# A change to a kernel

A Trainium2 kernel in Tile. Each change is traced through the code before it is run; then its result is given, and at the end why.

## The inputs

From the reference program:

~~~python
D_MODEL = 2048
BATCH = 1
SEQ = 256
DEPTH = 2
HEAD_DIM = 128
GRID_W = 64
NA_HEADS = 8
NA_WIDTH = NA_HEADS * HEAD_DIM
NA_WIN_R = 8
NA_WIN_C = 16
WA_HEADS = 8
WA_KV_HEADS = 2
WA_WIDTH = WA_HEADS * HEAD_DIM
WA_KV_WIDTH = WA_KV_HEADS * HEAD_DIM
WA_WINDOW = 128
WA_BLOCK = 128
MIX_WIDTH = NA_WIDTH + WA_WIDTH
PROJ_SPLITS = (NA_WIDTH, NA_WIDTH, NA_WIDTH, WA_WIDTH, WA_KV_WIDTH, WA_KV_WIDTH)
PROJ_WIDTH = sum(PROJ_SPLITS)
D_FF = 5632
CONV_W = 3
ROPE_THETA = 10000.0
EPS = 1e-6
NEG = -1e30
kernel_name = "hybrid_na_swa_convffn_encoder"
_drawn_inputs = setup_inputs
def setup_inputs(seed: int = 0) -> dict:
    key = jax.random.key(seed)
    ks = jax.random.split(key, 20)
    f32 = jnp.float32
    nrm = lambda k, shp, sc: jax.random.normal(k, shp, f32) * sc
    centre = jnp.zeros((CONV_W, 1), f32).at[CONV_W // 2].set(1.0)
    return {
        "x": nrm(ks[0], (BATCH, SEQ, D_MODEL), 1.0),
        "positions": jnp.arange(SEQ, dtype=jnp.int32),
        "ln1_g": 1.0 + nrm(ks[1], (DEPTH, D_MODEL), 0.02),
        "w_in": nrm(ks[2], (DEPTH, D_MODEL, PROJ_WIDTH), D_MODEL ** -0.5),
        "qn_a": 1.0 + nrm(ks[3], (DEPTH, HEAD_DIM), 0.02),
        "kn_a": 1.0 + nrm(ks[4], (DEPTH, HEAD_DIM), 0.02),
        "rpb": nrm(ks[5], (DEPTH, NA_HEADS, 2 * NA_WIN_R - 1, 2 * NA_WIN_C - 1), 0.1),
        "qn_b": 1.0 + nrm(ks[6], (DEPTH, HEAD_DIM), 0.02),
        "kn_b": 1.0 + nrm(ks[7], (DEPTH, HEAD_DIM), 0.02),
        "sink": nrm(ks[8], (DEPTH, WA_HEADS), 0.5),
        "on_a": 1.0 + nrm(ks[9], (DEPTH, NA_WIDTH), 0.02),
        "on_b": 1.0 + nrm(ks[10], (DEPTH, WA_WIDTH), 0.02),
        "w_out": nrm(ks[11], (DEPTH, MIX_WIDTH, D_MODEL), 0.5 * MIX_WIDTH ** -0.5),
        "ln2_g": 1.0 + nrm(ks[12], (DEPTH, D_MODEL), 0.02),
        "w_up": nrm(ks[13], (DEPTH, D_MODEL, 2 * D_FF), D_MODEL ** -0.5),
        "conv_w": centre[None] + nrm(ks[14], (DEPTH, CONV_W, 2 * D_FF), 0.3),
        "conv_b": nrm(ks[15], (DEPTH, 2 * D_FF), 0.01),
        "w_down": nrm(ks[16], (DEPTH, D_FF, D_MODEL), 0.5 * D_FF ** -0.5),
    }
def setup_inputs(seed=0):
    import zlib
    import numpy as np
    out = dict(_drawn_inputs(seed))
    spreads = {}
    factors = {'ln1_g': 2.709,
     'qn_a': 8.0,
     'kn_a': 8.0,
     'qn_b': 7.474,
     'kn_b': 7.626,
     'sink': 8.0,
     'on_a': 5.636,
     'on_b': 5.418,
     'ln2_g': 4.459,
     'conv_b': 8.0}
    for name, (base, spread) in spreads.items():
        noise = np.random.default_rng([zlib.crc32(name.encode()), seed]).standard_normal(out[name].shape)
        drawn = base * np.exp(spread * noise) if base else spread * noise
        out[name] = __import__('jax').numpy.asarray(drawn.astype(out[name].dtype))
    for name, factor in factors.items():
        out[name] = (out[name] * factor).astype(out[name].dtype)
    return out
~~~

## The kernel

This version passes the check below. Parts that the changes do not touch are left out, as marked.

~~~python
import math
from contextlib import ExitStack
import numpy as np
import concourse.bass as bass
import concourse.tile as tile
from concourse import mybir
from concourse._compat import with_exitstack
from concourse.masks import make_identity
F32 = mybir.dt.float32
F32R = mybir.dt.float32r
I32 = mybir.dt.int32
AF = mybir.ActivationFunctionType
ALU = mybir.AluOpType
AX = mybir.AxisListType
P = 128
L = 2
T = 256
TT = T // P
D = 2048
KD = D // P
HD = 128
NH = 8
GRID_W = 64
WIN_R = 8
WIN_C = 16
WINDOW = 128
FF = 5632
NF = FF // P
FG = 4
CHUNKS = (8, 8, 8, 8, 12)
PART = 8
PAIRS = PART // 2
MIDS = 17
NB = 4
EPS = 1e-6
NEG = -1e30
JOBS = ("va0", "kvb", "qb0", "qb1", "ka0", "qa0", "qa1", "ka1", "va1")
NJ = len(JOBS)
KW = T // 2 + WIN_C // 2 * (T // GRID_W)
SCALE = 1.0 / math.sqrt(HD)
LOAD_AHEAD = 3
SPLIT_AHEAD = 4
AHEAD_PRIO = 40
SHIFT = 48
UP_AT = 56
WARM = 14
SPARE = 3 * (("qT", 3),)
@with_exitstack
def encoder_kernel(
    ctx: ExitStack,
# ... lines 51 to 53 left out
):
    nc = tc.nc
    const = ctx.enter_context(tc.tile_pool(name="const", bufs=1))
    wp = ctx.enter_context(tc.tile_pool(name="wp", bufs=2))
    act = ctx.enter_context(tc.tile_pool(name="act", bufs=1))
    work = ctx.enter_context(tc.tile_pool(name="work", bufs=2))
    psum = ctx.enter_context(tc.tile_pool(name="psum", bufs=4, space=bass.MemoryType.PSUM))
    def load_const(name, shape, src, dt=F32):
        t = const.tile(shape, dt, name=name)
        nc.sync.dma_start(out=t, in_=src)
        return t
    x = const.tile([P, TT, D], F32, name="x")
    const.tile([P, SHIFT], F32, name="shift")
    head = const.tile([P, 2 * L * KD + 2 * T], F32, name="head")
    ln_g = head[:, 0:2 * L * KD].rearrange("p (w l k) -> p w l k", w=2, l=L)
    ident = const.tile([P, P], F32, name="ident")
    make_identity(nc, ident)
    ones = const.tile([P, P], F32, name="ones")
    nc.vector.memset(ones, 1.0)
    power = const.tile([P, TT * 4], F32, name="power")
    nc.vector.memset(power, -0.5)
    halfpi = const.tile([P, 1], F32, name="halfpi")
    nc.vector.memset(halfpi, math.pi / 2)
    def mm(ps, lhsT, rhs, start, stop):
        nc.tensor.matmul(ps, lhsT, rhs, start=start, stop=stop, skip_group_check=True)
    def rsqrt(ps, inv_n, dst, tag):
        v = work.tile(list(dst.shape), F32, name="v_" + tag, bufs=1)
        nc.vector.tensor_scalar(v, ps, inv_n, EPS, op0=ALU.mult, op1=ALU.add)
        e = power[:, 0:math.prod(dst.shape[1:])]
        if len(dst.shape) == 3:
            e = e.rearrange("p (t h) -> p t h", t=TT)
        nc.gpsimd.tensor_tensor(dst, v, e, op=ALU.pow)
    def split(hi, lo, src, scale=None):
        if scale is None:
            high = nc.scalar.activation(hi, src, AF.Copy)
            nc.vector.tensor_sub(lo, src, hi.bitcast(F32))
        else:
            high = nc.scalar.activation(hi, src, AF.Copy, scale=scale)
            nc.vector.scalar_tensor_tensor(lo, src, scale, hi.bitcast(F32),
                                           op0=ALU.mult, op1=ALU.subtract)
        return high
    def add_square(acc, src, first):
        sq = acc if first else work.tile([P, T], F32, name="sq", bufs=2)
        nc.scalar.activation(sq, src, AF.Square)
        if not first:
            nc.gpsimd.tensor_add(acc, acc, sq)
    xs = {}
    st = {}
    def prep_x(l, which, k, src):
        xs[k] = act.tile([P, 2, T], F32R, name=f"xs{k}")
        split(xs[k][:, 0], xs[k][:, 1], src, ln_g[:, which, l, k:k + 1])
    def square_x(nb):
        if nb == 0:
            st["ss"] = act.tile([P, TT, NB + 24], F32, name="ss_x")[:, :, 0:NB]
        for tt in range(TT):
            sq = work.tile([P, TT, T], F32, name="prob", bufs=2)
            nc.scalar.activation(sq.rearrange("p t n -> p (t n)"), x[:, tt, nb * 512:(nb + 1) * 512], AF.Square,
                                 accum_out=st["ss"][:, tt, nb:nb + 1])
    def turn_x(l, which, nb):
        for k in range(4 * nb, 4 * nb + 4, 2):
            ps = psum.tile([P, 2, T], F32, name="S", bufs=2)
            for j in range(2):
                for tt in range(TT):
                    nc.tensor.transpose(ps[:, j, tt * P:(tt + 1) * P], x[:, tt, (k + j) * P:(k + j + 1) * P], ident)
            for j in range(2):
                prep_x(l, which, k + j, ps[:, j, :])
    def stat_x(which):
        v = work.tile([P, TT], F32, name="ssum", bufs=2)
        nc.vector.reduce_sum(v, st["ss"], axis=AX.X)
        st["r1"] = act.tile([P, TT], F32, name="r1")
        rsqrt(v, 1.0 / D, st["r1"], "c2")
        if which == 1:
            d = work.tile([P, 4, HD], F32, name="tq", bufs=2)
            for tt in range(TT):
                nc.vector.tensor_scalar(d[:, tt], ident, st["r1"][:, tt:tt + 1], None, op0=ALU.mult)
            ps = psum.tile([P, T], F32, name="pv", bufs=1)
            mm(ps, ones, d[:, 0:TT].rearrange("p t d -> p (t d)"), True, True)
            st["r2"] = act.tile([P, T], F32, name="acc_b")
            nc.scalar.activation(st["r2"], ps, AF.Copy)
    def stat_o(grp):
        ps = psum.tile([P, TT], F32, name="pv", bufs=1)
        for tt in range(TT):
            mm(ps[:, tt:tt + 1], acc_o[grp][:, tt * P:(tt + 1) * P], ones[:, 0:1], True, True)
        st["ro"] = act.tile([P, TT], F32, name="ro", bufs=2)
        rsqrt(ps, 1.0 / (NH * HD), st["ro"], "c2")
    rope = {}
    def rope_base():
        W = [P, TT, HD // 2]
        posf = const.tile([P, TT], F32, name="posf")
        nc.vector.tensor_copy(posf, par["pos"])
        tmp = work.tile([P, 4, HD], F32, name="tq", bufs=2)
# ... lines 145 to 151 left out
        for _ in range(8):
# ... lines 153 to 157 left out
        def nearest(dst, src, unit):
            magic = 1.5 * 2.0 ** 23 * unit
            nc.vector.tensor_scalar(dst, src, i2p, magic, op0=ALU.mult, op1=ALU.add)
            nc.vector.tensor_scalar(dst, dst, magic, None, op0=ALU.subtract)
        def less(dst, k, c):
            nc.vector.scalar_tensor_tensor(dst, k, -c, dst, op0=ALU.mult, op1=ALU.add)
# ... lines 164 to 179 left out
        sin = const.tile(W, F32, name="sin")
        cos = const.tile(W, F32, name="cos")
        nc.scalar.activation(k2, r, AF.Abs)
        nc.scalar.activation(sin, r, AF.Sin)
        nc.scalar.activation(cos, k2, AF.Sin, scale=-1.0, bias=halfpi)
        rope["sin"], rope["cos"] = sin, cos
    def load_qk_g(l):
        par["qk_g"] = act.tile([P, 4, HD], F32, name="qk_g")
        nc.sync.dma_start(out=par["qk_g"], in_=a["qk_g"][l].partition_broadcast(P))
    def rope_tables(l):
        h = HD // 2
        for n, w, s in (("q", 2, SCALE), ("k", 3, 1.0)):
            ta = act.tile([P, TT, HD], F32, name=f"ta_{n}")
            tb = act.tile([P, TT, HD], F32, name=f"tb_{n}")
            for tt in range(TT):
                g1, g2 = par["qk_g"][:, w, 0:h], par["qk_g"][:, w, h:HD]
                for dst, tr, g, sg in ((ta[:, tt, 0:h], "cos", g1, s), (ta[:, tt, h:HD], "cos", g2, s),
                                       (tb[:, tt, 0:h], "sin", g2, -s), (tb[:, tt, h:HD], "sin", g1, s)):
                    nc.vector.scalar_tensor_tensor(dst, rope[tr][:, tt], sg, g, op0=ALU.mult, op1=ALU.mult)
            rope[n] = ta, tb
        gq = act.tile([P, HD], F32, name="gq")
        nc.vector.tensor_scalar(gq, par["qk_g"][:, 0], SCALE, None, op0=ALU.mult)
        rope["ga"] = gq, par["qk_g"][:, 1]
    qT, kT, V, acc_o = {}, {}, {}, {}
    os = {}
    def evac_v(ps, cols, key):
        n = len(range(*cols.indices(512)))
        if key[0] == "b":
            V[key] = act.tile([P, 2, TT, n], F32R, name="v_b", bufs=1)
            for tt in range(TT):
                split(V[key][:, 0, tt], V[key][:, 1, tt], ps[:, tt, cols], st["r1"][:, tt:tt + 1])
            return
        v = act.tile([P, TT, n], F32, name="v_a", bufs=1)
        for tt in range(TT):
            nc.scalar.activation(v[:, tt, :], ps[:, tt, cols], AF.Copy, scale=st["r1"][:, tt:tt + 1])
        V[key] = v
    def evac_qk(ps, nh, kind):
# ... lines 217 to 219 left out
        ss = work.tile([P, TT, 4], F32, name="ss", bufs=2)
        for tt in range(TT):
            q = work.tile([P, 4, HD], F32, name="qtok", bufs=3)[:, :nh, :]
            nc.scalar.activation(q, ps[:, tt, :n].rearrange("p (h d) -> p h d", h=nh), AF.Copy,
                                 scale=st["r1"][:, tt:tt + 1])
            sq = work.tile([P, 4, HD], F32, name="tq", bufs=2)[:, :nh, :]
# ... lines 226 to 228 left out
        if nh < 4:
            ssv = work.tile([P, TT, nh], F32, name="ssk", bufs=1)
            nc.vector.tensor_copy(ssv, ss[:, :, :nh])
            ss = ssv
        r = work.tile([P, TT, nh], F32, name=f"r_qk{nh}", bufs=2)
        rsqrt(ss, 1.0 / HD, r, f"qk{nh}")
        for tt in range(TT):
# ... lines 236 to 240 left out
            else:
                ta, tb = rope["q" if isq else "k"]
                h = HD // 2
                t = work.tile([P, 4, HD], F32, name="tq", bufs=2)[:, :nh, :]
# ... lines 245 to 247 left out
                nc.vector.tensor_add(q, q, t)
        return qn
    def transpose_qk(qn, nh, store, base, bufs, tag, two_parts):
        for p in range(0, nh, 2):
            ps = psum.tile([P, 2, T], F32, name="tr", bufs=1)
# ... lines 253 to 255 left out
            if two_parts:
                t = [act.tile([P, 2, T], F32R, name=n, bufs=k) for n, k in ((tag, bufs), ("mid", MIDS))]
                split(*t, ps)
                for j in range(2):
                    store[base + p + j] = [w[:, j, :] for w in t]
            else:
                t = act.tile([P, 2, T], F32, name=tag, bufs=bufs)
                nc.scalar.activation(t, ps, AF.Copy)
                for j in range(2):
                    store[base + p + j] = t[:, j, :]
    sm = {}
    def load_bias(l, h):
        b = work.tile([P, TT, KW], F32, name="bias", bufs=2)
        nc.sync.dma_start(out=b, in_=a["bias"][l, h])
        sm["bias", h] = b
    def thrice(ps, w, mv, first, last):
        for i, (p, m) in enumerate(((0, 0), (1, 0), (0, 1))):
            mm(ps, w[p], mv[m], first and i == 0, last and i == 2)
    def scores(l, grp, h):
        q = qT[grp, h]
        k = kT[grp, h if grp == "a" else h // 4]
        ps = psum.tile([P, TT, T], F32, name="S", bufs=2)
        if grp == "a":
            p = prob_a[h % len(prob_a)]
            b = sm.pop(("bias", h))
            keys = [slice(tt * (T - KW), tt * (T - KW) + KW) for tt in range(TT)]
            init = 3e38
        else:
            p = work.tile([P, TT, T], F32, name="prob", bufs=2)
            b = par["mask_b"]
            keys = [slice(0, T)] * TT
            init = par["nsink"][:, l * NH + h:l * NH + h + 1]
        n = keys[0].stop
# ... lines 289 to 293 left out
        nm = work.tile([P, TT], F32, name="nm", bufs=3)
        rs = work.tile([P, TT], F32, name="rs", bufs=3)
# ... lines 296 to 301 left out
        if grp == "b":
            es = work.tile([P, TT], F32, name="es", bufs=2)
# ... lines 304 to 309 left out
    def transpose_p(grp, h):
        p = sm.pop((grp, h))
        ps = psum.tile([P, TT, T], F32, name="tr", bufs=1)
# ... lines 313 to 315 left out
        if grp == "a":
            t = work.tile([P, TT, T], F32, name="pT", bufs=4)
# ... lines 318 to 320 left out
        else:
            t = [work.tile([P, TT, T], F32R, name="pT", bufs=4) for _ in range(2)]
            split(*t, ps)
        sm["T", grp, h] = t
    def values(l, grp, h):
        t = sm.pop(("T", grp, h))
        ps = psum.tile([P, T], F32, name="pv", bufs=1)
        if grp == "a":
# ... lines 329 to 336 left out
        if h == 0:
            acc_o[grp] = act.tile([P, T], F32, name=f"acc_{grp}")
        k = g * NH + h
        os[k] = act.tile([P, 2, T], F32R, name="mid", bufs=MIDS)
        split(os[k][:, 0], os[k][:, 1], ps, par["on_g"][:, l, g, h:h + 1])
        add_square(acc_o[grp], ps, h == 0)
    quanta = []
    side = {}
    def at(q, f, *args, half=1):
        side.setdefault((q, half), []).append((f, args))
    def two(ps, w_h, w_l, mv, first, last):
        mm(ps, w_h, mv, first, False)
        mm(ps[:, 1], w_l, mv[:, 0], False, last)
    def three(ps, terms, hv, lv, first, last, apart=False):
        n = len(terms)
        order = [(x_part, w, tt) for x_part, w in ((0, hv), (1, hv), (0, lv)) for tt in range(TT)]
        if apart:
            order.sort(key=lambda o: o[2])
        for x_part, w, tt in order:
            for i, x2 in enumerate(terms):
                mm(ps[:, tt], x2[:, x_part, tt * P:(tt + 1) * P], w[:, i],
                   first and w is hv and x_part == 0 and i == 0, last and w is lv and i == n - 1)
    cur = {}
    def banks(key, first):
        if first:
            cur[key] = psum.tile([P, TT, 512], F32, name="mm", bufs=2)
        return cur[key]
    def q_win(l, j, u):
        def body(q, half, hi, lo):
            ps = banks("in", u == 0 and half == 0)
            hv, lv = (w.rearrange("p (k n) -> p k n", k=2) for w in (hi, lo))
            k = 4 * u + 2 * half
            three(ps, (xs[k], xs[k + 1]), hv, lv, k == 0, k == KD - 2)
            if half == 0:
                return
            if u == 0 and j == 0 and l > 0:
                load_qk_g(l)
            if u == 2 and j == 1:
                rope_tables(l)
            if u == 3:
                if l == 0 and j == 0:
                    at(q + 4, done_win, q, l, j, ps, half=0)
                else:
                    done_win(q, l, j, ps)
        return body
    def done_win(q, l, j, ps):
        name = JOBS[j]
        if name == "kvb":
            evac_v(ps, slice(256, 512), ("b", 0))
            qn = evac_qk(ps, 2, "kb")
            at(q + 5, transpose_qk, qn, 2, _Keyed(kT, "b"), 0, 1, "kTb", True)
        elif name[0] == "v":
            g = int(name[2])
            evac_v(ps, slice(0, 512), ("a", g))
        else:
            g = int(name[2])
            grp = name[1]
            qn = evac_qk(ps, 4, name[:2])
            at(q + 3, transpose_qk, qn, 4, _Keyed(qT if name[0] == "q" else kT, grp), 4 * g,
               3 if name[0] == "q" else 2, name[0] + "T", grp == "b")
            if name in ("qb0", "qb1", "qa0", "ka1"):
# ... lines 398 to 405 left out
    def add_x(nb, ps, r=None):
        xv = x[:, :, nb * 512:(nb + 1) * 512]
        if r is None and not isinstance(ps, _Both):
            nc.vector.tensor_add(xv, xv, ps)
        elif r is None:
            for tt in range(TT):
                nc.vector.tensor_add(xv[:, tt], xv[:, tt], ps[:, tt])
        else:
            for tt in range(TT):
                nc.vector.scalar_tensor_tensor(xv[:, tt], ps[:, tt], r[:, tt:tt + 1], xv[:, tt],
                                               op0=ALU.mult, op1=ALU.add)
    def q_wout(l, grp, nb, u):
        def body(q, half, hi, lo):
            g = 0 if grp == "a" else 1
            ps = banks("out", u == 0 and half == 0)
            hv, lv = (w.rearrange("p (k n) -> p k n", k=2) for w in (hi, lo))
            h = 4 * u + 2 * half
            three(ps, (os[g * NH + h], os[g * NH + h + 1]), hv, lv, h == 0, h == NH - 2)
            if nb == 0 and u == 0 and half == 1:
                stat_o(grp)
            if u == 1 and half == 1:
                if grp == "b":
                    add_x(nb, ps, st["ro"])
                else:
                    whole_x(q, l, 1, nb, ps, st["ro"])
        return body
    def whole_x(q, l, which, nb, ps, r=None, after=(1, 0)):
        with tc.high_priority(offset=4 * AHEAD_PRIO if nb == NB - 1 else 0):
            add_x(nb, ps, r)
        at(q + after[0], square_x, nb, half=after[1])
        at(q + after[0], turn_x, l, which, nb, half=after[1])
        if nb == NB - 1:
            at(q + 1, stat_x, which)
    gs = {}
    count = {}
    def middle(l, f):
        name, bufs = "mid", MIDS
        if f >= NF - CHUNKS[-1]:
            k = count[l] = count.get(l, 0) + 1
            if k > MIDS:
                name, bufs = SPARE[k - MIDS - 1]
        return act.tile([P, 2, T], F32R, name=name, bufs=bufs)
    def q_up(l, f, u):
        def body(q, half, hi, lo):
            if u == 0 and half == 0:
                cur["up"] = psum.tile([P, 2, 2, T], F32, name="mm", bufs=2)
            ps = cur["up"]
            hv, lv = (w.rearrange("p (k j n) -> p k j n", k=4, j=2) for w in (hi, lo))
            for j in range(2):
                for kk in range(4):
                    k = 8 * u + 4 * half + kk
                    two(ps[:, j], hv[:, kk, j], lv[:, kk, j], xs[k], k == 0, k == KD - 1)
            if u == 1 and half == 1:
                glu(l, f, ps)
        return body
    def glu(l, f, ps):
        ux = halo[f % 2]
        r = T // GRID_W
        t = work.tile([P, 2, T], F32, name="prob", bufs=2)
        nc.scalar.activation(t, ps[:, :, 0], AF.Copy)
        nc.vector.tensor_add(t, t, ps[:, :, 1])
        nc.vector.tensor_mul(ux[:, :, r:r + T], t, st["r2"][:, None, :].to_broadcast([P, 2, T]))
        nc.gpsimd.tensor_copy(ux[:, :, 1:r], ux[:, :, T:T + r - 1])
        nc.gpsimd.tensor_copy(ux[:, :, T + r:T + 2 * r - 1], ux[:, :, r + 1:2 * r])
        y = work.tile([P, 2, T], F32, name="pT", bufs=4)
        for j in range(2):
            c = j * NF + f
            w0, w1, w2, b = (par["conv"][:, l, i, c:c + 1] for i in range(4))
            nc.scalar.activation(y[:, j, :], ux[:, j, r:r + T], AF.Identity, scale=w1, bias=b)
            for w, o in ((w0, 0), (w2, 2 * r)):
                nc.vector.scalar_tensor_tensor(y[:, j, :], ux[:, j, o:o + T], w, y[:, j, :],
                                               op0=ALU.mult, op1=ALU.add)
        nc.scalar.activation(t[:, 0, :], y[:, 0, :], AF.Silu)
        m = work.tile([P, T], F32, name="bias", bufs=2)
        nc.vector.tensor_mul(m, t[:, 0, :], y[:, 1, :])
        gs[f] = middle(l, f)
        split(gs[f][:, 0], gs[f][:, 1], m)
        ms[f] = m
        if f % 2 and f < NF - CHUNKS[-1] + PART:
            sums_mid(l, f // 2, ms.pop(f - 1), ms.pop(f))
    ms, ss = {}, {}
    def sums_mid(l, p, m1, m2):
        a, b = slice(0, P), slice(P, T)
        v = work.tile([P, 4, HD], F32, name="tq", bufs=2)
        nc.vector.tensor_add(v[:, 0], m1[:, b], m2[:, b])
        nc.vector.tensor_sub(v[:, 1], v[:, 0], m1[:, a])
        nc.vector.tensor_sub(v[:, 2], m1[:, a], m1[:, b])
        nc.vector.tensor_sub(v[:, 3], m2[:, a], v[:, 1])
        for i in range(2):
            t = middle(l, 2 * p)
            split(t[:, 0], t[:, 1], v[:, 2 * i:2 * i + 2].rearrange("p j n -> p (j n)"))
            for j in range(2):
                ss[p, 2 * i + j] = t[:, :, j * P:(j + 1) * P]
    def q_seven(l, c, i):
        f = sum(CHUNKS[:c]) + 2 * i
        p = f // 2
        a, b = slice(0, P), slice(P, T)
        def body(q, part, hi, lo):
            if i == 0 and part == 0:
                t = psum.tile([P, 2, 512], F32, name="mm", bufs=2)
                ps = {1: t[:, 0], 6: t[:, 1]}
                for n, name, k in ((5, "S", 2), (7, "S", 2), (3, "tr", 1), (4, "pv", 1)):
                    ps[n] = psum.tile([P, 512], F32, name=name, bufs=k)
                cur["seven"] = ps
            ps = cur["seven"]
            hv, lv = (w.rearrange("p (k n) -> p k n", k=2) for w in (hi, lo))
            todo = (((3, ss[p, 3]), (1, gs[f][:, :, a])),
                    ((7, ss[p, 2]), (5, ss[p, 0])),
                    ((4, gs[f + 1][:, :, b]), (6, ss[p, 1])))[part]
            for j, (n, x2) in enumerate(todo):
                for x_part, w in ((0, hv), (1, hv), (0, lv)):
                    mm(ps[n], x2[:, x_part], w[:, j], i == 0 and x_part == 0 and w is hv,
                       i == PAIRS - 1 and w is lv)
            if i == PAIRS - 1 and part == 2:
                with tc.high_priority(offset=AHEAD_PRIO):
                    add_seven(ps)
        return body
    def add_seven(ps):
        t = work.tile([P, 4, HD], F32, name="tq", bufs=2).rearrange("p a d -> p (a d)")
        x11, x12 = x[:, 0, 0:512], x[:, 0, 512:1024]
        x21, x_2, x2_ = x[:, 1, 0:512], x[:, :, 512:1024], x[:, 1, 0:1024].rearrange("p (j n) -> p j n", j=2)
        both = lambda v: v[:, None, :].to_broadcast([P, 2, 512])
        nc.vector.tensor_add(x11, x11, ps[1])
        nc.scalar.activation(t, ps[1], AF.Copy)
        nc.vector.tensor_add(t, t, ps[6])
        nc.vector.tensor_add(x12, x12, t)
        nc.vector.tensor_add(x12, x12, ps[3])
        nc.vector.tensor_add(x_2, x_2, both(ps[5]))
        nc.vector.tensor_add(t, t, ps[7])
        nc.vector.tensor_add(x2_, x2_, both(t))
        nc.vector.tensor_sub(x21, x21, ps[4])
    def leave_x(q, l, nb, after):
        if l + 1 < L:
            at(q + after[0], square_x, nb, half=after[1])
            at(q + after[0], turn_x, l + 1, 0, nb, half=after[1])
            if nb == NB - 1:
                at(q + after[0], stat_x, 0)
        else:
            m = slice(nb * 512, (nb + 1) * 512)
            for tt in range(TT):
                nc.sync.dma_start(out=out[:, tt, m], in_=x[:, tt, m])
    def q_plain(l, c):
        f0 = sum(CHUNKS[:c])
        def body(q, half, hi, lo):
            if half == 0:
                cur["dn"] = psum.tile([P, TT, 512], F32, name="mm", bufs=2)
            ps = cur["dn"][:, 0]
            hv, lv = (w.rearrange("p (k n) -> p k n", k=2) for w in (hi, lo))
            for x_part, w in ((0, hv), (1, hv), (0, lv)):
                for i in range(2):
                    mm(ps, gs[f0 + 4 * half + 2 * i + 1][:, x_part, 0:P], w[:, i],
                       half == 0 and i == 0 and x_part == 0 and w is hv, half == 1 and i == 1 and w is lv)
            if half == 1:
                xv = x[:, 0, 0:512]
                nc.vector.tensor_add(xv, xv, ps)
        return body
    def q_down(l, c, nb, g):
        f0, nf, i0 = sum(CHUNKS[:c]), CHUNKS[c], FG * g
        def body(q, half, hi, lo):
            if nb >= 2:
                if nf > PART and i0 == 0 and half == 0:
                    cur["dn"] = psum.tile([P, TT, 512], F32, name="mm", bufs=2)
                ps = cur["dn"]
            elif half == 0:
                ps = cur["dn", nb] = (psum.tile([P, TT, 512], F32, name="mm", bufs=2) if nb == 0 else
                                      _Both(*(psum.tile([P, 512], F32, name=n, bufs=1) for n in ("tr", "pv"))))
            else:
                ps = cur["dn", nb]
            hv, lv = (w.rearrange("p (k n) -> p k n", k=2) for w in (hi, lo))
            i = i0 + 2 * half
            last = l == L - 1 and c == len(CHUNKS) - 1 and nb == NB - 1
            cut = nf - FG if last or nb < 2 else 0
            if last and i >= cut:
                if i == cut:
                    add_x(nb, ps)
                    cur["end"] = [psum.tile([P, 512], F32, name="S", bufs=2) for _ in range(TT)]
                ps = _Both(*cur["end"])
            three(ps, (gs[f0 + i], gs[f0 + i + 1]), hv, lv, i in (0, cut), i in (cut - 2, nf - 2),
                  last and i == nf - 2)
            if i < nf - 2:
                return
            if last:
                for tt in range(TT):
                    xv = x[:, tt, nb * 512:(nb + 1) * 512]
                    nc.vector.tensor_add(xv, xv, ps[:, tt])
                    for j in range(2):
                        m = slice(nb * 512 + j * 256, nb * 512 + (j + 1) * 256)
                        (nc.sync, nc.scalar)[j].dma_start(out=out[:, tt, m], in_=x[:, tt, m])
                return
            with tc.high_priority(offset=4 * AHEAD_PRIO if c == len(CHUNKS) - 1 and nb == NB - 1 else 0):
                add_x(nb, ps)
            if c == len(CHUNKS) - 1:
                leave_x(q, l, nb, ((3, 0), (1, 1), (5, 0), (1, 1))[nb])
        return body
    for l in range(L):
        for j in range(NJ):
            for u in range(4):
                quanta.append((a["w_in"][l, j, u], q_win(l, j, u), ""))
        for grp in "ba":
            for nb in range(NB):
                for u in range(2):
                    quanta.append((a["w_out"][l, 0 if grp == "a" else 1, nb, u], q_wout(l, grp, nb, u), ""))
        f = 0
        for c, nf in enumerate(CHUNKS):
            up = lambda f: [(a["w_up"][l, f, u], q_up(l, f, u), "up") for u in range(2)]
            down = lambda nb, g: [(a["w_down"][l, sum(CHUNKS[:c]) // FG + g, nb], q_down(l, c, nb, g), "")]
            seven = lambda i: [(a["w_seven"][l, c, i], q_seven(l, c, i), "seven")]
            end = sum(CHUNKS[:c]) + PART + 1
            while f < end:
                quanta += up(f)
                f += 1
            quanta.append((a["w_plain"][l, c], q_plain(l, c), ""))
            if nf == PART:
                for i in range(PAIRS):
                    quanta += seven(i) + down(2 + i // 2, i % 2)
            else:
                for i in range(PAIRS):
                    quanta += seven(i)
                    if f < NF:
                        quanta += up(f)
                        f += 1
                for nb, g in ((2, 0), (2, 1), (2, 2), (0, 2), (3, 0), (1, 2), (3, 1), (3, 2)):
                    quanta += down(nb, g)
    steps = [(q, h) for q in range(len(quanta)) for h in range(3 if quanta[q][2] == "seven" else 2)]
    raw, hl, left, loads, highs = {}, {}, {}, {}, {}
    def load(q, parts=1):
        if q < len(quanta):
            raw[q] = wp.tile([P, 2048], F32, name="raw", bufs=3)
            left[q] = 3 if quanta[q][2] == "seven" else 2
            m = 2048 // parts
            for j in range(parts):
                loads[q] = nc.sync.dma_start(out=raw[q][:, j * m:(j + 1) * m], in_=quanta[q][0][:, j * m:(j + 1) * m])
    def split_seven(w, part, hi, lo):
        hv, lv = (t.rearrange("p (k n) -> p k n", k=2) for t in (hi, lo))
        if part == 1:
            nc.vector.tensor_sub(w[:, 1:3], w[:, 1:3], w[:, 2:4])
            nc.vector.tensor_add(w[:, 3], w[:, 3], w[:, 1])
            nc.vector.tensor_sub(w[:, 0], w[:, 3], w[:, 0])
        return split(hv, lv, (w[:, 1::2], w[:, 1:3], w[:, 0::3])[part])
    def split_w(s, parts=1):
        if s < len(steps):
            q, half = steps[s]
            kind = quanta[q][2]
            o = UP_AT if kind == "up" else 0
            hl[s] = tuple(wp.tile([P, 1024 + 64], F32R, name=t, bufs=SPLIT_AHEAD + 1)[:, o:o + 1024]
                          for t in ("whi", "wlo"))
            with tc.high_priority(offset=AHEAD_PRIO if s >= KD // 2 else 0):
                if kind == "seven":
                    highs[s] = split_seven(raw[q].rearrange("p (k n) -> p k n", k=4), half, *hl[s])
                else:
                    m = 1024 // parts
                    for j in range(parts):
                        highs[s] = split(*(t[:, j * m:(j + 1) * m] for t in hl[s]),
                                         raw[q][:, half * 1024 + j * m:half * 1024 + (j + 1) * m])
            left[q] -= 1
            if left[q] == 0:
                del raw[q]
                load(q + LOAD_AHEAD)
    xT = []
    nc.scalar.dma_start(out=head, in_=a["head"])
    for i in range(KD // 2):
        if i == 0:
            xT.append(head[:, 2 * L * KD:].rearrange("p (j t) -> p j t", j=2))
            continue
        xT.append(act.tile([P, 2, T], F32, name="mid", bufs=MIDS))
        if i < 3:
            nc.scalar.dma_start(out=xT[i], in_=a["xT"][:, 2 * i:2 * i + 2, :])
        if i == 1:
            nc.scalar.activation(const.tile([P, 1], F32, name="junk"), halfpi, AF.Copy)
    def first_x(i):
        for j in range(2):
            prep_x(0, 0, 2 * i + j, xT[i][:, j, :])
    load(0, 4)
    load(1)
    for i in range(3, KD // 2):
        nc.sync.dma_start(out=xT[i], in_=a["xT"][:, 2 * i:2 * i + 2, :])
        if i == 5:
            load(2)
    par = {}
    def load_x(nb):
        n = slice(nb * 512, (nb + 1) * 512)
        with tc.issue_after(loads[LOAD_AHEAD + nb].ins):
            nc.sync.dma_start(out=x[:, :, n], in_=a["x"][:, :, n])
    def square_first(nb):
        with tc.issue_after(highs[2 * (LOAD_AHEAD + nb) + 1].ins):
            square_x(nb)
    def load_rest():
        with tc.issue_after(loads[LOAD_AHEAD + NB].ins):
            load_small()
    def load_small():
        par["mask_b"] = xT[0]
        nc.sync.dma_start(out=par["mask_b"], in_=a["mask_b"])
        for n, shape, src in (
                ("sink", [P, L * NH], a["sink"].partition_broadcast(P)),
                ("on_g", [P, L, 2, NH], a["on_g"]),
                ("conv", [P, L, 4, 2 * NF], a["conv"])):
            par[n] = load_const(n, shape, src)
        par["nsink"] = const.tile([P, L * NH], F32, name="nsink")
        nc.vector.tensor_scalar(par["nsink"], par["sink"], -1.0, None, op0=ALU.mult)
    prob_a = []
    halo = []
    for i in range(2):
        halo.append(const.tile([P, 2, T + 2 * T // GRID_W], F32, name=f"halo{i}"))
        nc.gpsimd.memset(halo[i], 0.0)
    for i in range(3):
        prob_a.append(const.tile([P, TT, T], F32, name=f"prob_a{i}"))
        nc.gpsimd.memset(prob_a[i], 0.0)
    ps = psum.tile([P, T], F32, name="pv", bufs=1)
    for i in range(WARM):
        mm(ps[:, 0:P], ones, ones, True, True)
    for i in range(SPLIT_AHEAD):
        first_x(i)
        split_w(i, 2 if i == 0 else 1)
    for n, shape, dt, src in (
            ("pos", [P, TT], I32, a["pos"]),
            ("inv", [P, HD // 2], F32, a["inv"].partition_broadcast(P))):
        par[n] = load_const(n, shape, src, dt)
    load_qk_g(0)
    for nb in range(NB):
        at(1 + nb, load_x, nb, half=0)
        at(3 + nb, square_first, nb, half=0)
    at(7, stat_x, 0, half=0)
# ... lines 728 to 731 left out
    for s, (q, half) in enumerate(steps):
# ... lines 733 to 739 left out
    def __init__(self, *tiles):
        self.tiles = tiles
    def __getitem__(self, i):
        return self.tiles[i[1]][i[0]]
class _Keyed:
    def __init__(self, d, k):
        self.d, self.k = d, k
    def __setitem__(self, i, v):
        self.d[self.k, i] = v
def _layout(inputs):
# ... lines 750 to 753 left out
    down = np.arange(T).reshape(rows, GRID_W).T.reshape(-1)
# ... lines 755 to 761 left out
    o["head"] = c(np.concatenate([ln_g.reshape(P, -1), o["xT"][:, :2].reshape(P, -1)], 1))
    o["qk_g"] = c(np.stack([f["qn_a"], f["kn_a"], f["qn_b"], f["kn_b"]], 1))
    o["sink"] = c(f["sink"].reshape(-1))
    o["on_g"] = c(np.stack([f["on_a"], f["on_b"]], 1).reshape(L, 2, NH, P).transpose(3, 0, 1, 2))
    conv = np.concatenate([f["conv_w"], f["conv_b"][:, None]], 1)
    o["conv"] = c(conv.reshape(L, 4, 2 * NF, P).transpose(3, 0, 1, 2))
    w = f["w_in"]
    qa, ka, va, qb = (w[:, :, i * 1024:(i + 1) * 1024] for i in range(4))
    kvb = w[:, :, 4096:]
    h = slice(0, 512), slice(512, 1024)
    js = {"kvb": kvb, "qb0": qb[..., h[0]], "qb1": qb[..., h[1]], "va0": va[..., h[0]], "va1": va[..., h[1]],
          "ka0": ka[..., h[0]], "ka1": ka[..., h[1]], "qa0": qa[..., h[0]], "qa1": qa[..., h[1]]}
    wi = np.stack([js[j] for j in JOBS], 1)
    o["w_in"] = c(wi.reshape(L, NJ, 4, 4, P, 512).transpose(0, 1, 2, 4, 3, 5)).reshape(L, NJ, 4, P, 2048)
    o["w_out"] = c(f["w_out"].reshape(L, 2, 2, 4, P, NB, 512).transpose(0, 1, 5, 2, 4, 3, 6)).reshape(
        L, 2, NB, 2, P, 2048)
    o["w_up"] = c(f["w_up"].reshape(L, 2, 8, P, 2, NF, P).transpose(0, 5, 1, 3, 2, 4, 6)).reshape(
        L, NF, 2, P, 2048)
    wd = f["w_down"]
    n = NF // PART
    four = wd[:, :n * PART * P, :1024].reshape(L, n, PART // 2, 2, P, 2, 512)
    o["w_seven"] = c(np.stack([four[:, :, :, k, :, m] for k, m in ((1, 0), (1, 1), (0, 1), (0, 0))], 4)).reshape(
        L, n, PART // 2, P, 2048)
    o["w_plain"] = c(four[:, :, :, 1, :, 0].transpose(0, 1, 3, 2, 4)).reshape(L, n, P, 2048)
    o["w_down"] = c(f["w_down"].reshape(L, NF // FG, FG, P, NB, 512).transpose(0, 1, 4, 3, 2, 5)).reshape(
        L, NF // FG, NB, P, 2048)
    r, cc = np.arange(T) // GRID_W, np.arange(T) % GRID_W
    wr = min(WIN_R, rows)
    r0 = np.clip(r - wr // 2, 0, rows - wr)
    c0 = np.clip(cc - WIN_C // 2, 0, GRID_W - WIN_C)
    inside = ((cc[None] >= c0[:, None]) & (cc[None] < c0[:, None] + WIN_C)
              & (r[None] >= r0[:, None]) & (r[None] < r0[:, None] + wr))
    dr = np.clip(r[None] - r[:, None], -(WIN_R - 1), WIN_R - 1) + WIN_R - 1
    dc = np.clip(cc[None] - cc[:, None], -(WIN_C - 1), WIN_C - 1) + WIN_C - 1
    bias = np.full((L, NH, T, T), NEG, np.float32)
    bias[:, :, inside] = f["rpb"][:, :, dr[inside], dc[inside]]
    bias = bias[:, :, down][:, :, :, down]
    bias = np.stack([bias[:, :, tt * P:(tt + 1) * P, tt * (T - KW):tt * (T - KW) + KW] for tt in range(TT)], 2)
    o["bias"] = c(bias.transpose(0, 1, 3, 2, 4))
    i = np.arange(T)
    mb = np.where(np.abs(i[:, None] - i[None]) <= WINDOW, np.float32(0), np.float32(NEG))
    mb = mb[down][:, down]
    o["mask_b"] = c(mb.reshape(TT, P, T).transpose(1, 0, 2).astype(np.float32))
    return o
def kernel(**inputs):
# ... lines 807 to 811 left out
    for name, arr in _layout(inputs).items():
        arrays[f"in_{name}"] = arr
        args[name] = nc.dram_tensor(f"in_{name}", arr.shape, mybir.dt.from_np(arr.dtype),
                                    kind="ExternalInput").ap()
    out = nc.dram_tensor("out_0", (P, TT, D), F32, kind="ExternalOutput").ap()
# ... lines 817 to 822 left out
~~~

## The check

Each version is built for the chip and then run in the instruction-level simulator with its race detector on. The run must end, and the outputs must be finite and agree with the reference within bounds. A version can fail by a data race, a semaphore race, a deadlock, NaN or inf, wrong values, a read of memory that it has not written, or a refusal by the build. The simulator fills memory that was never written with NaN and refuses most reads of bytes that still belong to an earlier tile. Tile gives a tile its slot at its first write; tiles of one tag take their slots in the order in which the code first writes them, while other ready work may be reordered; a deadlock over slots is found when the kernel is built.

## Change 1, to the kernel above

~~~diff
--- before.py
+++ after.py
@@ -30,6 +30,7 @@
 CHUNKS = (8, 8, 8, 8, 12)
 PART = 8
 PAIRS = PART // 2
+WHOLE = (0, 2)
 MIDS = 17
 NB = 4
 EPS = 1e-6
@@ -44,7 +45,8 @@
 SHIFT = 48
 UP_AT = 56
 WARM = 14
-SPARE = 3 * (("qT", 3),)
+MIDDLE = MIDS * (("mid", MIDS, 1),) + 3 * (("qT", 3, 1),) + 2 * (("kT", 2, 1),) + (
+    ("kTb", 1, 1), ("v_a", 1, 2), ("v_b", 1, 2))
 @with_exitstack
 def encoder_kernel(
     ctx: ExitStack,
@@ -264,6 +266,14 @@
                 for j in range(2):
                     store[base + p + j] = t[:, j, :]
     sm = {}
+    prob_a = []
+    def tile_a(n):
+        t = act.tile([P, 2 * (T + 32)], F32, name="prob_a", bufs=3)[:, 0:2 * n].rearrange("p (t n) -> p t n", t=2)
+        nc.gpsimd.memset(t, 0.0)
+        return t
+    def load_conv(l):
+        par["conv"] = act.tile([P, 4, 2 * NF], F32, name="conv")
+        nc.sync.dma_start(out=par["conv"], in_=a["conv"][:, l])
     def load_bias(l, h):
         b = work.tile([P, TT, KW], F32, name="bias", bufs=2)
         nc.sync.dma_start(out=b, in_=a["bias"][l, h])
@@ -341,6 +351,7 @@
         split(os[k][:, 0], os[k][:, 1], ps, par["on_g"][:, l, g, h:h + 1])
         add_square(acc_o[grp], ps, h == 0)
     quanta = []
+    late = set()
     side = {}
     def at(q, f, *args, half=1):
         side.setdefault((q, half), []).append((f, args))
@@ -373,6 +384,9 @@
                 load_qk_g(l)
             if u == 2 and j == 1:
                 rope_tables(l)
+            if u == 0 and j == 2:
+                prob_a[:] = [tile_a(T) for _ in range(3)]
+                load_conv(l)
             if u == 3:
                 if l == 0 and j == 0:
                     at(q + 4, done_win, q, l, j, ps, half=0)
@@ -438,17 +452,23 @@
             at(q + 1, stat_x, which)
     gs = {}
     count = {}
-    def middle(l, f):
-        name, bufs = "mid", MIDS
-        if f >= NF - CHUNKS[-1]:
-            k = count[l] = count.get(l, 0) + 1
-            if k > MIDS:
-                name, bufs = SPARE[k - MIDS - 1]
-        return act.tile([P, 2, T], F32R, name=name, bufs=bufs)
+    halo = []
+    free = []
+    def middle():
+        if not free:
+            name, bufs, n = MIDDLE[count["mid"] % len(MIDDLE)]
+            count["mid"] += 1
+            t = act.tile([P, n, 2, T], F32R, name=name, bufs=bufs)
+            free.extend(t[:, i] for i in range(n))
+        return free.pop(0)
     def q_up(l, f, u):
         def body(q, half, hi, lo):
             if u == 0 and half == 0:
                 cur["up"] = psum.tile([P, 2, 2, T], F32, name="mm", bufs=2)
+                if f == 0:
+                    count["mid"] = 0
+                    free.clear()
+                    halo[:] = [tile_a(T + 2 * T // GRID_W) for _ in range(2)]
             ps = cur["up"]
             hv, lv = (w.rearrange("p (k j n) -> p k j n", k=4, j=2) for w in (hi, lo))
             for j in range(2):
@@ -470,7 +490,7 @@
         y = work.tile([P, 2, T], F32, name="pT", bufs=4)
         for j in range(2):
             c = j * NF + f
-            w0, w1, w2, b = (par["conv"][:, l, i, c:c + 1] for i in range(4))
+            w0, w1, w2, b = (par["conv"][:, i, c:c + 1] for i in range(4))
             nc.scalar.activation(y[:, j, :], ux[:, j, r:r + T], AF.Identity, scale=w1, bias=b)
             for w, o in ((w0, 0), (w2, 2 * r)):
                 nc.vector.scalar_tensor_tensor(y[:, j, :], ux[:, j, o:o + T], w, y[:, j, :],
@@ -478,7 +498,7 @@
         nc.scalar.activation(t[:, 0, :], y[:, 0, :], AF.Silu)
         m = work.tile([P, T], F32, name="bias", bufs=2)
         nc.vector.tensor_mul(m, t[:, 0, :], y[:, 1, :])
-        gs[f] = middle(l, f)
+        gs[f] = middle()
         split(gs[f][:, 0], gs[f][:, 1], m)
         ms[f] = m
         if f % 2 and f < NF - CHUNKS[-1] + PART:
@@ -492,11 +512,11 @@
         nc.vector.tensor_sub(v[:, 2], m1[:, a], m1[:, b])
         nc.vector.tensor_sub(v[:, 3], m2[:, a], v[:, 1])
         for i in range(2):
-            t = middle(l, 2 * p)
+            t = middle()
             split(t[:, 0], t[:, 1], v[:, 2 * i:2 * i + 2].rearrange("p j n -> p (j n)"))
             for j in range(2):
                 ss[p, 2 * i + j] = t[:, :, j * P:(j + 1) * P]
-    def q_seven(l, c, i):
+    def q_seven(l, c, i, g=0):
         f = sum(CHUNKS[:c]) + 2 * i
         p = f // 2
         a, b = slice(0, P), slice(P, T)
@@ -518,12 +538,13 @@
                        i == PAIRS - 1 and w is lv)
             if i == PAIRS - 1 and part == 2:
                 with tc.high_priority(offset=AHEAD_PRIO):
-                    add_seven(ps)
+                    add_seven(ps, 1024 * g)
         return body
-    def add_seven(ps):
+    def add_seven(ps, n):
         t = work.tile([P, 4, HD], F32, name="tq", bufs=2).rearrange("p a d -> p (a d)")
-        x11, x12 = x[:, 0, 0:512], x[:, 0, 512:1024]
-        x21, x_2, x2_ = x[:, 1, 0:512], x[:, :, 512:1024], x[:, 1, 0:1024].rearrange("p (j n) -> p j n", j=2)
+        x1, x2 = slice(n, n + 512), slice(n + 512, n + 1024)
+        x11, x12 = x[:, 0, x1], x[:, 0, x2]
+        x21, x_2, x2_ = x[:, 1, x1], x[:, :, x2], x[:, 1, n:n + 1024].rearrange("p (j n) -> p j n", j=2)
         both = lambda v: v[:, None, :].to_broadcast([P, 2, 512])
         nc.vector.tensor_add(x11, x11, ps[1])
         nc.scalar.activation(t, ps[1], AF.Copy)
@@ -544,7 +565,7 @@
             m = slice(nb * 512, (nb + 1) * 512)
             for tt in range(TT):
                 nc.sync.dma_start(out=out[:, tt, m], in_=x[:, tt, m])
-    def q_plain(l, c):
+    def q_plain(l, c, g=0):
         f0 = sum(CHUNKS[:c])
         def body(q, half, hi, lo):
             if half == 0:
@@ -556,7 +577,7 @@
                     mm(ps, gs[f0 + 4 * half + 2 * i + 1][:, x_part, 0:P], w[:, i],
                        half == 0 and i == 0 and x_part == 0 and w is hv, half == 1 and i == 1 and w is lv)
             if half == 1:
-                xv = x[:, 0, 0:512]
+                xv = x[:, 0, 1024 * g:1024 * g + 512]
                 nc.vector.tensor_add(xv, xv, ps)
         return body
     def q_down(l, c, nb, g):
@@ -607,27 +628,39 @@
                     quanta.append((a["w_out"][l, 0 if grp == "a" else 1, nb, u], q_wout(l, grp, nb, u), ""))
         f = 0
         for c, nf in enumerate(CHUNKS):
-            up = lambda f: [(a["w_up"][l, f, u], q_up(l, f, u), "up") for u in range(2)]
             down = lambda nb, g: [(a["w_down"][l, sum(CHUNKS[:c]) // FG + g, nb], q_down(l, c, nb, g), "")]
-            seven = lambda i: [(a["w_seven"][l, c, i], q_seven(l, c, i), "seven")]
-            end = sum(CHUNKS[:c]) + PART + 1
-            while f < end:
-                quanta += up(f)
-                f += 1
-            quanta.append((a["w_plain"][l, c], q_plain(l, c), ""))
-            if nf == PART:
+            seven = lambda i, g=0: [(a["w_seven"][l, c, g, i], q_seven(l, c, i, g), "seven")]
+            plain = lambda g=0: [(a["w_plain"][l, c, g], q_plain(l, c, g), "")]
+            def ups(n):
+                nonlocal f
+                while f < n:
+                    late.add(len(quanta) + 1)
+                    quanta.extend((a["w_up"][l, f, u], q_up(l, f, u), "up") for u in range(2))
+                    f += 1
+            ups(sum(CHUNKS[:c]) + PART + 1)
+            quanta += plain()
+            if c in WHOLE:
+                for g in range(2):
+                    if g:
+                        quanta += plain(g)
+                    for i in range(PAIRS):
+                        quanta += seven(i, g)
+                        ups(f + 1)
+            elif nf == PART:
                 for i in range(PAIRS):
-                    quanta += seven(i) + down(2 + i // 2, i % 2)
+                    quanta += seven(i)
+                    if i % 2 == 0:
+                        ups(f + 1)
+                    else:
+                        quanta += down(2 + i // 2, 0) + down(2 + i // 2, 1)
             else:
                 for i in range(PAIRS):
                     quanta += seven(i)
-                    if f < NF:
-                        quanta += up(f)
-                        f += 1
+                    ups(min(f + 1, NF))
                 for nb, g in ((2, 0), (2, 1), (2, 2), (0, 2), (3, 0), (1, 2), (3, 1), (3, 2)):
                     quanta += down(nb, g)
     steps = [(q, h) for q in range(len(quanta)) for h in range(3 if quanta[q][2] == "seven" else 2)]
-    raw, hl, left, loads, highs = {}, {}, {}, {}, {}
+    raw, hl, left, loads, highs, lows = {}, {}, {}, {}, {}, {}
     def load(q, parts=1):
         if q < len(quanta):
             raw[q] = wp.tile([P, 2048], F32, name="raw", bufs=3)
@@ -642,21 +675,36 @@
             nc.vector.tensor_add(w[:, 3], w[:, 3], w[:, 1])
             nc.vector.tensor_sub(w[:, 0], w[:, 3], w[:, 0])
         return split(hv, lv, (w[:, 1::2], w[:, 1:3], w[:, 0::3])[part])
+    def low(s):
+        kind = quanta[steps[s][0]][2]
+        o = UP_AT if kind == "up" else 0
+        return wp.tile([P, 1024 + 64], F32R, name="wlo", bufs=SPLIT_AHEAD + 2)[:, o:o + 1024]
     def split_w(s, parts=1):
         if s < len(steps):
             q, half = steps[s]
             kind = quanta[q][2]
             o = UP_AT if kind == "up" else 0
-            hl[s] = tuple(wp.tile([P, 1024 + 64], F32R, name=t, bufs=SPLIT_AHEAD + 1)[:, o:o + 1024]
-                          for t in ("whi", "wlo"))
+            hi = wp.tile([P, 1024 + 64], F32R, name="whi", bufs=SPLIT_AHEAD + 1)[:, o:o + 1024]
+            w = slice(half * 1024, (half + 1) * 1024)
             with tc.high_priority(offset=AHEAD_PRIO if s >= KD // 2 else 0):
-                if kind == "seven":
-                    highs[s] = split_seven(raw[q].rearrange("p (k n) -> p k n", k=4), half, *hl[s])
+                if s in lows:
+                    lo = lows.pop(s)
+                    highs[s] = nc.scalar.activation(hi, raw[q][:, w], AF.Copy)
+                elif kind == "seven":
+                    lo = low(s)
+                    highs[s] = split_seven(raw[q].rearrange("p (k n) -> p k n", k=4), half, hi, lo)
                 else:
+                    lo = low(s)
                     m = 1024 // parts
                     for j in range(parts):
-                        highs[s] = split(*(t[:, j * m:(j + 1) * m] for t in hl[s]),
+                        highs[s] = split(*(t[:, j * m:(j + 1) * m] for t in (hi, lo)),
                                          raw[q][:, half * 1024 + j * m:half * 1024 + (j + 1) * m])
+                hl[s] = hi, lo
+                if half == 0 and q in late:
+                    w = slice(1024, 2048)
+                    lo = lows[s + 1] = low(s + 1)
+                    nc.scalar.activation(lo, raw[q][:, w], AF.Copy, scale=-1.0)
+                    nc.gpsimd.dma_start(out=lo, in_=quanta[q][0][:, w], accum_op=ALU.add)
             left[q] -= 1
             if left[q] == 0:
                 del raw[q]
@@ -697,19 +745,10 @@
         nc.sync.dma_start(out=par["mask_b"], in_=a["mask_b"])
         for n, shape, src in (
                 ("sink", [P, L * NH], a["sink"].partition_broadcast(P)),
-                ("on_g", [P, L, 2, NH], a["on_g"]),
-                ("conv", [P, L, 4, 2 * NF], a["conv"])):
+                ("on_g", [P, L, 2, NH], a["on_g"])):
             par[n] = load_const(n, shape, src)
         par["nsink"] = const.tile([P, L * NH], F32, name="nsink")
         nc.vector.tensor_scalar(par["nsink"], par["sink"], -1.0, None, op0=ALU.mult)
-    prob_a = []
-    halo = []
-    for i in range(2):
-        halo.append(const.tile([P, 2, T + 2 * T // GRID_W], F32, name=f"halo{i}"))
-        nc.gpsimd.memset(halo[i], 0.0)
-    for i in range(3):
-        prob_a.append(const.tile([P, TT, T], F32, name=f"prob_a{i}"))
-        nc.gpsimd.memset(prob_a[i], 0.0)
     ps = psum.tile([P, T], F32, name="pv", bufs=1)
     for i in range(WARM):
         mm(ps[:, 0:P], ones, ones, True, True)
@@ -779,10 +818,10 @@
         L, NF, 2, P, 2048)
     wd = f["w_down"]
     n = NF // PART
-    four = wd[:, :n * PART * P, :1024].reshape(L, n, PART // 2, 2, P, 2, 512)
-    o["w_seven"] = c(np.stack([four[:, :, :, k, :, m] for k, m in ((1, 0), (1, 1), (0, 1), (0, 0))], 4)).reshape(
-        L, n, PART // 2, P, 2048)
-    o["w_plain"] = c(four[:, :, :, 1, :, 0].transpose(0, 1, 3, 2, 4)).reshape(L, n, P, 2048)
+    four = wd[:, :n * PART * P].reshape(L, n, PART // 2, 2, P, 2, 2, 512)
+    o["w_seven"] = c(np.stack([four[:, :, :, k, :, :, m] for k, m in ((1, 0), (1, 1), (0, 1), (0, 0))], 5).transpose(
+        0, 1, 4, 2, 3, 5, 6)).reshape(L, n, 2, PART // 2, P, 2048)
+    o["w_plain"] = c(four[:, :, :, 1, :, :, 0].transpose(0, 1, 4, 3, 2, 5)).reshape(L, n, 2, P, 2048)
     o["w_down"] = c(f["w_down"].reshape(L, NF // FG, FG, P, NB, 512).transpose(0, 1, 4, 3, 2, 5)).reshape(
         L, NF // FG, NB, P, 2048)
     r, cc = np.arange(T) // GRID_W, np.arange(T) % GRID_W
~~~

### Trace

1. The diff in order.
 - `WHOLE = (0, 2)` and the `MIDDLE` table replace `SPARE`; tags mid, qT, kT, kTb, v_a, v_b.
 - `tile_a` makes three `prob_a` and two `halo` tiles under one tag `prob_a`, bufs 3; `load_conv` loads `conv` per layer.
 - `q_win` calls both at u 0, j 2; `q_up` remakes `halo` and resets the counter at f 0; `glu` indexes `conv` without l.
 - `middle()` hands out tiles in a cycle, two per v_a or v_b tile.
 - `q_seven`, `add_seven`, `q_plain` take a column half g.
 - The quanta loop is reordered: chunks 0 and 2 run sevens for both halves; chunks 1 and 3 put an `ups` after seven(0) and seven(2). Tag mm in PSUM is touched by this.
 - `split_w` computes some `wlo` by a negated Copy plus an accumulating DMA; wlo has 6 slots.
 - Constants `conv`, `halo`, `prob_a` are removed; `_layout` reshapes `w_seven` and `w_plain`.

2. SBUF space. Removed per partition: conv 2816, halo 2 × 2112 = 4224, prob_a 3 × 2048 = 6144; sum 13184. Added: conv 1408, prob_a 3 × 576 × 4 = 6912, one wlo slot 1088 × 4 = 4352; sum 12672. Growth is -512 bytes. The borrowed tags keep their size: kTb 2048, v_a 2 × 512 × 4 = 4096 against `[P, 2, 2, T]` = 4096, v_b 4096. Space closes.

3. `tile_a` and `load_conv`. Who writes the bytes first? The memset covers exactly the 512 or 528 columns in the view, and `halo` is written before `glu` reads it. The three slots are free for `halo` once the prob_a readers end, and the attention work precedes f 0. `conv` for layer l is loaded at job 2, long before `glu`. Part of `scores` is left out, but it indexes `prob_a[h % len(prob_a)]`, which is three by then. This closes.

4. `wlo` by DMA. `late` holds the index of each u = 1 quantum of `w_up`. At half 0, `lo` for s+1 receives `-round(w)` by the Copy with scale -1.0, then `nc.gpsimd.dma_start(out=lo, ..., accum_op=ALU.add)` adds w from DRAM. Is the queue legal? The Trainium skill's page "DMA: Bandwidth & Descriptors" ties accumulate, and a float32r destination counted as a cast, to GpSimd; this one is on GpSimd. Both writes go to one tile, so Tile orders them. wlo tiles are still first written in step order, s then s+1. No fault there.

5. `_layout`. `four[:, :, :, k, :, :, m]` has axes (L, n, pair, P, g, 512). Stacked at 5 and transposed by (0, 1, 4, 2, 3, 5, 6) it is (L, n, g, pair, P, 4, 512), matching `a["w_seven"][l, c, g, i]`. `w_plain` becomes (L, n, g, P, pair, 512). Both match. Chunks 0 and 2 then cover columns 0 to 2047 with g 0 and 1, and `add_seven` shifts every view by n. Arithmetic closes.

6. `middle()` slots. The order is gs0, gs1, two ss of pair 0, and so on: tile 16 is gs8, tile 26 is the first ss of pair 6. Tile 27, in `glu` of f 13, is again mid and needs one of tiles 0 to 3. f 13 follows seven(0, 1), the last reader of gs0, gs1 and pair 0. A middle trip: tile 43 (f 21) needs a mid slot; gs8, which holds one, is last read in down(3, 0) of chunk 1, which is earlier. The last trip: tiles 81 to 83 (f 41 to 43) take mid slots of tiles from chunk 3, done. 44 + 40 = 84 tiles in all. This ring does not block.

7. PSUM tag mm, bufs 2, in a WHOLE chunk. Plain allocates `cur["dn"]` and its last access is the `tensor_add` at its half 1, since no down follows. Seven(0) takes one slot for `t`, held through `add_seven`. Each up takes the other and lets it go after `glu`. Two at a time fits.

8. The same tag in chunk 1 (nf = 8, not WHOLE). The order is plain, seven(0), up 17, seven(1), down(2, 0), down(2, 1), seven(2), up 18, seven(3), down(3, 0), down(3, 1). Which tile does a down use there? `if nf > PART and i0 == 0 and half == 0:` is false for nf = 8, so `ps = cur["dn"]` is the tile that `q_plain` made. `q_down` is not in the diff. So `dn` is accessed until the `add_x` of down(3, 1). Seven's `t` is accessed until `add_seven`, after seven(3). Both mm slots are therefore held when `cur["up"] = psum.tile(..., name="mm", bufs=2)` of f 17 wants its first write. Before the change only downs stood between the sevens in such chunks, and those needed no new mm tile; the chunk with interleaved ups had nf > PART, where `dn` is made afresh after the sevens.

9. Can the scheduler reorder out of it by running the later sevens and downs before up 17? They need no new mm tile, but they need weights. `whi` has SPLIT_AHEAD + 1 = 5 slots, first written in step order. Up 17 has four steps (two quanta, two halves); their whi tiles stay held, because their matmuls cannot start. One slot remains. Seven(1), the two downs of nb 2 and seven(2) could pass through it one step at a time. Then the next whi is up 18's first step, which takes the last slot; its matmuls need an mm tile whose first write comes after up 17's. Seven(3) and down(3, *) come later in whi order and never get a slot. But `t` is freed only after seven(3), and `dn` only after down(3, 1).

10. The cycle is closed: up 17 waits for a release of `dn` or `t`; those wait for seven(3) and down(3, 1); those wait for whi slots; the whi slots wait for up 17 and up 18. No other mm tile can help: bufs is 2 and both are named. S, tr and pv are separate tags. Step 6's finding that the mid ring is free of blocks does not help, since the block is in PSUM.

11. Weighing. The accumulating DMA, the layout, the middle ring and the space all close on quoted lines. The mm cycle holds for every schedule, since even the most favourable reordering ends at up 18, and it is met in layer 0, chunk 1. It concerns tile slots, so it should be found when the kernel is built, before any value is computed. The forecast is a deadlock.

Verdict before the run: it deadlocks (chance of passing: 4 in 100).

### Result

The version deadlocked.

~~~text
DeadlockException: Deadlock detected!
Tile conv_10231 (needed by I-10232, InstDMACopy from kernel.py::276) is waiting for a slot of tag 'conv' (without tag= or offset=, a tile's tag is its name) of pool 'act' (bufs=1); all of that tag's slots are held by conv_653.
Tile prob_a_10227 (needed by I-10228, InstMemset from kernel.py::272) is waiting for a slot of tag 'prob_a' (without tag= or offset=, a tile's tag is its name) of pool 'act' (bufs=3); all of that tag's slots are held by prob_a_10225, prob_a_3062, prob_a_3064.
Tile mm_5397 (needed by I-5398, InstMatmult from kernel.py::80) is waiting for a slot of tag 'mm' (without tag= or offset=, a tile's tag is its name) of pool 'psum' (bufs=2); all of that tag's slots are held by mm_5335, mm_5359.
Tile raw_5617 (needed by I-5618, InstDMACopy from kernel.py::670) is waiting for a slot of tag 'raw' (without tag= or offset=, a tile's tag is its name) of pool 'wp' (bufs=3); all of that tag's slots are held by raw_5513, raw_5535, raw_5582.
Tile whi_5613 (needed by I-5615, InstActivation from kernel.py::90) is waiting for a slot of tag 'whi' (without tag= or offset=, a tile's tag is its name) of pool 'wp' (bufs=5); all of that tag's slots are held by whi_5342, whi_5353, whi_5370, whi_5383, whi_5596.
If the tiles on a line above must be live at the same time, raise bufs= for their tag or give some of them another tag.
  line 856, in kernel: with tile.TileContext(nc, schedule_with_timeline_sim=True) as tc:
~~~

## Trying a fix

Steps 8 to 10 found this fault: mm_5397 is the up tile, mm_5335 and mm_5359 are `cur["dn"]` and seven's `t`, and whi_5613 waits behind it. The raw, conv and prob_a lines follow. The downs need a tile made after up 17's.

~~~diff
--- before.py
+++ after.py
@@ -585,5 +585,5 @@
         def body(q, half, hi, lo):
             if nb >= 2:
-                if nf > PART and i0 == 0 and half == 0:
+                if i0 == 0 and half == 0:
                     cur["dn"] = psum.tile([P, TT, 512], F32, name="mm", bufs=2)
                 ps = cur["dn"]
~~~

Plain's tile now ends at its own add. Besides `t`, one mm slot serves up 17, the nb 2 downs, up 18 and the nb 3 downs in turn, in chunk 3 as well. Each pair of downs starts at i 0 and is added at i 6, so the sums are unchanged. Chunk 4 keeps its behaviour and no space is added. The accumulating DMA into `wlo` and the borrowed slots have not yet been run, which is the main risk. Chance of passing: 86 in 100.

The patched version passed the check.

The run confirms that making `dn` afresh for the downs ends the deadlock, and that the `wlo` transfer and the borrowed slots hold in the simulator; the patched version was not run on a chip. The patch cures the fault. Nothing of the change is given up, and no second place needs mending: the one line serves chunks 1 and 3. The one line was the whole patch, so the run tested it alone.

## Why change 1 failed

The deciding rule is about slots, and the message states it: tiles of one tag that must be live at the same time cannot exceed its `bufs`, here 2. A tile that several quanta share stays live until its last access. Work placed between them must find another slot, unless the remaining accesses can run first; here the first-write order of `whi` and its five slots forbade that.

Before the change, only downs, which reused `dn`, stood between the sevens of an eight-tile chunk. The chunk with interleaved ups has nf = 12 and remade `dn` afterwards.

On a chip. The build stops while the instructions are being ordered, so no program exists and nothing reaches a chip.

The trace in hindsight. Step 8 decided it, by evaluating the condition for nf = 8 and counting the live tiles against two slots; step 9 closed the escape through reordering. Recounted and in agreement: 13184 and 12672 bytes in step 2, the 27-tile ring, gs8 as tile 16, and 84 tiles in all in step 6, and the transposed axes in step 5. Step 9 rested on the split running ahead in step order, although the main loop is partly left out. The patched version keeps the accumulating DMA, the ring and the layout as the change wrote them, and its pass supports steps 4 to 6.

To carry over. When work is interleaved into a loop, list every tile, in PSUM or in SBUF, still awaiting a later access at that point and count it against its tag's bufs. A full tag is only a wait while some holder can finish without the waiting work; it is a deadlock when every holder's last access depends on that work, through data, first-write order or the slots of another tag. Evaluate each conditional allocation for the new chunk kinds, since a tile shared across stages is held until its last access.
